# A change to a kernel

A Trainium2 kernel in Tile. Each change is traced through the code before it is run; then its result is given, and at the end why.

## The inputs

From the reference program:

~~~python
D_MODEL = 1024
BATCH = 1
SEQ = 256
DEPTH = 2
HEAD_DIM = 64
N_HEADS = D_MODEL // HEAD_DIM
N_HEADS_A = N_HEADS // 2
N_HEADS_B = N_HEADS - N_HEADS_A
WIDTH_A = N_HEADS_A * HEAD_DIM
WIDTH_B = N_HEADS_B * HEAD_DIM
CHUNK = 128
Q_BLOCK = 128
CONV_WIDTH = 3
CONV_DIM = D_MODEL
D_FF = ((8 * D_MODEL // 3 + 127) // 128) * 128
MACARON_WEIGHT = 0.5
N_SUB = 3
N_EVEN = (DEPTH + 1) // 2
N_ODD = DEPTH // 2
EPS = 1e-6
kernel_name = "hybrid_gmlp_stickbreak_shortconv_macaron_adaln"
_drawn_inputs = setup_inputs
def setup_inputs(seed: int = 0) -> dict:
    key = jax.random.key(seed)
    ks = jax.random.split(key, 18)
    f32 = jnp.float32
    D = D_MODEL
    def nrm(k, shape, fan_in):
        return jax.random.normal(k, shape, f32) * (fan_in ** -0.5)
    return {
        "x": jax.random.normal(ks[0], (BATCH, SEQ, D), f32),
        "c": jax.random.normal(ks[1], (BATCH, D), f32),
        "mod_w": nrm(ks[2], (DEPTH, D, 3 * N_SUB * D), D) * 0.5,
        "mod_b": 0.02 * jax.random.normal(ks[3], (DEPTH, 3 * N_SUB * D), f32),
        "norm_g": 1.0 + 0.02 * jax.random.normal(ks[4], (DEPTH, N_SUB, D), f32),
        "ffn_w_gate": nrm(ks[5], (DEPTH, 2, D, D_FF), D),
        "ffn_w_up": nrm(ks[6], (DEPTH, 2, D, D_FF), D),
        "ffn_w_down": nrm(ks[7], (DEPTH, 2, D_FF, D), D_FF),
        "hy_w_in": nrm(ks[8], (N_EVEN, D, 2 * WIDTH_A + 3 * WIDTH_B), D),
        "hy_w_out": nrm(ks[9], (N_EVEN, WIDTH_A + WIDTH_B, D), WIDTH_A + WIDTH_B),
        "gm_vnorm_g": 1.0 + 0.02 * jax.random.normal(ks[10], (N_EVEN, WIDTH_A), f32),
        "gm_w_s": nrm(ks[11], (N_EVEN, N_HEADS_A, CHUNK, CHUNK), CHUNK),
        "gm_b_s": 1.0 + 0.02 * jax.random.normal(ks[12], (N_EVEN, N_HEADS_A, CHUNK), f32),
        "sc_w_in": nrm(ks[13], (N_ODD, D, 3 * CONV_DIM), D),
        "sc_conv_w": nrm(ks[14], (N_ODD, CONV_WIDTH, CONV_DIM), CONV_WIDTH),
        "sc_w_out": nrm(ks[15], (N_ODD, CONV_DIM, D), CONV_DIM),
        "final_norm_g": 1.0 + 0.02 * jax.random.normal(ks[16], (D,), f32),
    }
def setup_inputs(seed=0):
    import zlib
    import numpy as np
    out = dict(_drawn_inputs(seed))
    spreads = {}
    factors = {'norm_g': 3.909, 'gm_vnorm_g': 8.0, 'gm_b_s': 8.0, 'final_norm_g': 2.86}
    for name, (base, spread) in spreads.items():
        noise = np.random.default_rng([zlib.crc32(name.encode()), seed]).standard_normal(out[name].shape)
        drawn = base * np.exp(spread * noise) if base else spread * noise
        out[name] = __import__('jax').numpy.asarray(drawn.astype(out[name].dtype))
    for name, factor in factors.items():
        out[name] = (out[name] * factor).astype(out[name].dtype)
    return out
~~~

## The kernel

This version passes the check below. Parts that the changes do not touch are left out, as marked.

~~~python
from contextlib import ExitStack
import concourse.bass as bass
import concourse.tile as tile
from concourse import mybir
from concourse._compat import with_exitstack
from concourse.masks import make_identity
F32 = mybir.dt.float32
F32R = mybir.dt.float32r
AF = mybir.ActivationFunctionType
ALU = mybir.AluOpType
AX = mybir.AxisListType
P = 128
D = 1024
S = 256
NC = D // P
D_FF = 2816
NFP = D_FF // 256
HD = 64
EPS = 1e-6
NS = 3
XC = S + 2
RAW = 4
HALF = 8
MRAW = 2
LEAD = 5
WARM = (6, 14, 24)
RK = 4
LOW = 3
SLACK = 200.0
AHEAD = 4
class Pace:
    HOP = 120.0
    def __init__(self):
        self.pe = self.dve = self.act = self.pool = self.dma = 0.0
        self.seen = {}
        self.rings = {}
    @staticmethod
    def span(ap):
        pitch = ap.ap[0][0]
        lo = ap.offset % pitch if pitch else ap.offset
        return ap.tensor.name, lo, lo + 1 + sum(abs(st) * (n - 1) for st, n in ap.ap[1:])
    def after(self, engine, ins, outs):
        t = 0.0
        for aps, reads in ((ins, False), (outs, True)):
            for ap in aps:
                name, lo, hi = self.span(ap)
                for (a, b, write, who), when in self.seen.get(name, {}).items():
                    if (write or reads) and a < hi and lo < b:
                        t = max(t, when if who == engine else when + self.HOP)
        return t
    def op(self, engine, cost, ins, outs):
        end = max(getattr(self, engine), self.after(engine, ins, outs)) + cost
        setattr(self, engine, end)
        for aps, write in ((ins, False), (outs, True)):
            for ap in aps:
                name, lo, hi = self.span(ap)
                self.seen.setdefault(name, {})[(lo, hi, write, engine)] = end
        return end
    def put(self, ap, when):
        name, lo, hi = self.span(ap)
        self.seen.setdefault(name, {})[(lo, hi, True, "")] = when
    def last(self, ap):
        return max(self.seen.get(ap.tensor.name, {"": 0.0}).values())
    def ring(self, key, bufs, ap):
        r = self.rings.setdefault(key, [])
        if len(r) >= bufs:
            self.put(ap, self.last(r[-bufs]))
        r.append(ap)
@with_exitstack
def trunk(ctx: ExitStack, tc: tile.TileContext, x, c, mod_w, cols,
# ... lines 71 to 73 left out
    const = ctx.enter_context(tc.tile_pool(name="const", bufs=1))
    rawp = ctx.enter_context(tc.tile_pool(name="raw", bufs=RAW))
    mrawp = ctx.enter_context(tc.tile_pool(name="mraw", bufs=MRAW))
    hip = ctx.enter_context(tc.tile_pool(name="hi", bufs=HALF))
    lop = ctx.enter_context(tc.tile_pool(name="lo", bufs=HALF))
    work = ctx.enter_context(tc.tile_pool(name="work", bufs=2))
    mix = ctx.enter_context(tc.tile_pool(name="mix", bufs=1))
    psg = ctx.enter_context(tc.tile_pool(name="psg", bufs=4, space=bass.MemoryType.PSUM))
    psd = ctx.enter_context(tc.tile_pool(name="psd", bufs=4, space=bass.MemoryType.PSUM))
    ctx.enter_context(tc.manual_schedule())
    clk = Pace()
    def free(ap):
        n = 1
        for d in ap.shape[1:]:
            n *= d
        return n
    def new(pool, tag, name, bufs, shape=(P, S), dtype=F32):
        t = pool.tile(list(shape), dtype, tag=tag, name=name, bufs=bufs)
        clk.ring((id(pool), tag), bufs, t)
        return t
    def gbank(name):
        return new(psg, "g", name, 4, (P, 512))
    def dbank(name):
        return new(psd, "d", name, 4, (P, 512))
    def mm(out_, lhsT, rhs, start, stop):
        n = free(rhs)
        clk.op("pe", max(109.0, n / 2.4 + 2.4) if rhs.dtype == F32R else max(215.0, n / 0.6), [lhsT, rhs], [out_])
        return nc.tensor.matmul(out=out_, lhsT=lhsT, rhs=rhs, start=start, stop=stop, skip_group_check=True)
    def tp(out_, in_, idn):
        clk.op("pe", 110.0, [in_, idn], [out_])
        nc.tensor.transpose(out=out_, in_=in_, identity=idn)
    state = {"on": False, "filling": False}
    def fill_dve(ins, outs):
        if not state["on"] or state["filling"]:
# ... lines 108 to 110 left out
        while True:
# ... lines 112 to 115 left out
            else:
                break
        state["filling"] = False
    def fill_act(ins, outs):
        if not state["on"] or state["filling"]:
            return
        state["filling"] = True
        t = clk.after("act", ins, outs) + 100
        while can_h() and hi_start() + 950 <= t:
            split_hi()
        state["filling"] = False
    def aps(*xs):
        return [x for x in xs if hasattr(x, "tensor")]
    def tt(out_, a, b, op):
        fill_dve([a, b], [out_])
        nc.vector.tensor_tensor(out=out_, in0=a, in1=b, op=op)
        return clk.op("dve", free(out_) / 0.96 + 70, [a, b], [out_])
    def ts(out_, a, s1, s2, op0, op1=None):
        kw = dict(op1=op1) if op1 is not None else {}
        fill_dve(aps(a, s1, s2), [out_])
        nc.vector.tensor_scalar(out=out_, in0=a, scalar1=s1, scalar2=s2, op0=op0, **kw)
        return clk.op("dve", free(out_) / 1.92 + 75, aps(a, s1, s2), [out_])
    def stt(out_, a, s, b, op0, op1):
        fill_dve(aps(a, s, b), [out_])
        nc.vector.scalar_tensor_tensor(out=out_, in0=a, scalar=s, in1=b, op0=op0, op1=op1)
        return clk.op("dve", free(out_) / 0.96 + 130, aps(a, s, b), [out_])
    def copy_v(out_, in_):
        fill_dve([in_], [out_])
        nc.vector.tensor_copy(out=out_, in_=in_)
        return clk.op("dve", free(out_) / 0.96 + 70, [in_], [out_])
    def dot_v(src, dst, scale, init):
        ins = [src, cond] + aps(scale, init)
        fill_dve(ins, [dst, src])
        nc.vector.tensor_tensor_reduce(out=src, in0=src, in1=cond, scale=scale, scalar=init, op0=ALU.mult,
                                       op1=ALU.add, accum_out=dst)
        return clk.op("dve", free(src) / 0.96 + 130, ins, [dst, src])
    def sum_v(out_, in_):
        fill_dve([in_], [out_])
        nc.vector.tensor_reduce(out=out_, in_=in_, axis=AX.X, op=ALU.add)
        return clk.op("dve", free(in_) / 0.96 + 70, [in_], [out_])
    def act(out_, in_, func, **kw):
        extra = aps(kw.get("bias"), kw.get("scale"), kw.get("accum_out"))
        fill_act([in_] + extra, [out_])
        nc.scalar.activation(out=out_, in_=in_, func=func, **kw)
        return clk.op("act", free(out_) * 0.833 + 92 * (1 + len(extra)), [in_] + extra, [out_])
    def cp(out_, in_):
        fill_act([in_], [out_])
        nc.scalar.copy(out=out_, in_=in_)
        return clk.op("act", free(out_) * 0.833 + 92, [in_], [out_])
    def mul(out_, in_, m):
        fill_act([in_] + aps(m), [out_])
        nc.scalar.mul(out=out_, in_=in_, mul=m)
        return clk.op("act", free(out_) * 0.833 + 185, [in_] + aps(m), [out_])
    def table(name):
        clk.act += 1285.0
        nc.scalar.preload_act_table_set(name)
    def mul_p(out_, a, b):
        nc.gpsimd.tensor_tensor(out=out_, in0=a, in1=b, op=ALU.mult)
        return clk.op("pool", free(out_) * 2.0 + 100, [a, b], [out_])
    def keep_if(t, pattern, cmp, mult=-1):
        nc.gpsimd.affine_select(out=t, in_=t, pattern=pattern, base=0, channel_multiplier=mult, compare_op=cmp,
                                fill=0.0)
        return clk.op("pool", free(t) * 1.0 + 110, [t], [t])
    rows_c = const.tile([8, P], F32, name="rows_c")
    nc.sync.dma_start(out=rows_c, in_=c.rearrange("b (r p) -> (b r) p", p=P))
    xT = const.tile([P, NC, S], F32, name="xT")
    for i in range(2):
        nc.sync.dma_start(out=xT[:, 4 * i:4 * i + 4, :], in_=x[:, 4 * i:4 * i + 4, :])
        clk.put(xT[:, 4 * i:4 * i + 4, :], 3600.0 + 1300 * i)
    G0, FG, CW, VG, MB = 0, 48, 56, 80, 84
    cols_sb = const.tile([P, 228], F32, name="cols_sb")
    nc.sync.dma_start(out=cols_sb, in_=cols)
    clk.put(cols_sb, 5500.0)
    cols_a = cols_sb[:, 0:MB]
    cols_b = cols_sb[:, MB:MB + 144].rearrange("p (l r) -> p l r", l=2)
    clk.put(rows_c, 2300.0)
    clk.dma = 5500.0
    ident = const.tile([P, P], F32, name="ident")
    make_identity(nc, ident)
    ones = const.tile([P, 1], F32, name="ones")
    nc.vector.memset(ones, 1.0)
    eps_t = const.tile([P, 1], F32, name="eps_t")
    nc.vector.memset(eps_t, EPS)
    mean_w = const.tile([P, P], F32, name="mean_w")
    nc.gpsimd.memset(mean_w, 1.0 / D)
    neg1 = const.tile([P, P], F32, name="neg1")
    nc.gpsimd.memset(neg1, -1.0)
    negtri = const.tile([P, P], F32, name="negtri")
    nc.gpsimd.memset(negtri, -1.0)
    keep_if(negtri, [[-1, P]], ALU.is_ge, 1)
    cond = const.tile([P, D], F32, name="cond")
    units = []
    order = []
    raws, ready, raw_free = {}, {}, {}
    his, los, h_done = {}, {}, {}
    used = {}
    q = dict(load=0, h=0, l=0, take=0)
    left = {}
    def add_unit(name, pieces, width=1024):
        units.append((name, pieces))
        left[len(units) - 1] = 2
        return len(units) - 1, width
    def add_halves(*us):
        for half in range(2):
            for u, width in us:
                order.append((u, half, width))
    def colunit(w, c0, name):
        return add_unit(name, [(0, 2048, 8, w[:, c0:c0 + 256].rearrange("(k p) n -> p k n", p=P))])
    def rowunit(w, r0, name):
        return add_unit(name, [(0, 2048, 2, w[r0:r0 + 256, :].rearrange("(k p) n -> p k n", p=P))])
    def load():
        u = q["load"]
        name, pieces = units[u]
        raw = new(rawp, "raw", "w_" + name, RAW, (P, 2048))
        for c0, n, k, src in pieces:
            dst = raw[:, c0:c0 + n]
            nc.sync.dma_start(out=dst if k is None else dst.rearrange("p (k n) -> p k n", k=k), in_=src)
            clk.dma = max(clk.dma, clk.last(raw) if raw.tensor.name in clk.seen else 0.0) + n * 1.42
        raws[u], ready[u] = raw, clk.dma + 2000.0
        clk.put(raw, ready[u])
        q["load"] += 1
    def can_load():
        u = q["load"]
        return u < len(units) and (u < RAW or u - RAW in raw_free)
    slots = {}
    extra = {"on": False, "end": 0, "held": 0}
    def slot():
        busy = {k for j, k in slots.items() if j not in used}
        n = HALF + 2 if extra["on"] and q["h"] < extra["end"] else HALF - extra["held"]
        last = {}
        for j, k in slots.items():
            last[k] = max(last.get(k, 0.0), used.get(j, 0.0))
        free_ = [(last.get(k, 0.0), k) for k in range(n) if k not in busy]
        return min(free_) if free_ else None
    def can_h():
        j = q["h"]
        return j < len(order) and order[j][0] in raws and j - q["l"] < 3 and slot() is not None
    def hi_start():
        j = q["h"]
        return max(clk.act, ready[order[j][0]], slot()[0] + clk.HOP)
    def half_tile(j, name, lo):
        k = slots[j]
        if k < HALF:
            return new(lop if lo else hip, "lo" if lo else "hi", name, HALF, (P, 1024), F32R)
        return new(mix, (("qT", "kT"), ("wsT", "vb"))[k - HALF][lo], name, 1, (P, 1024), F32R)
    def split_hi():
        j = q["h"]
        u, half, width = order[j]
        slots[j] = slot()[1]
        hi = half_tile(j, f"h_{units[u][0]}_{half}", 0)[:, 0:width]
        h_done[j] = cp(hi, raws[u][:, half * width:(half + 1) * width])
        his[j] = hi
        q["h"] += 1
    def can_l():
        return q["l"] < q["h"]
    def lo_start():
        return max(clk.dve, h_done[q["l"]] + clk.HOP)
    def split_lo():
        j = q["l"]
        u, half, width = order[j]
        lo = half_tile(j, f"l_{units[u][0]}_{half}", 1)[:, 0:width]
        tt(lo, raws[u][:, half * width:(half + 1) * width], his[j].bitcast(F32), ALU.subtract)
        los[j] = lo
        left[u] -= 1
        if left[u] == 0:
            raw_free[u] = clk.dve
            del raws[u]
        q["l"] += 1
    def take():
        j = q["take"]
        q["take"] += 1
        while q["l"] <= j:
            while can_load():
                load()
            if can_h() and q["h"] <= j:
                split_hi()
            else:
                split_lo()
        return j, his.pop(j), los.pop(j)
    mod_cols = {}
    mod_units = [(l, v) for l in range(2) for v in range(9) if l or v > 1]
# ... lines 297 to 299 left out
    def mod_load():
        i = mq["load"]
        l, v = mod_units[i // 4]
        part = i % 4
        raw = new(mrawp, "mraw", f"mw{l}{v}{part}", MRAW, (P, 2, D))
        nc.sync.dma_start(out=raw, in_=mod_w[l, v, 2 * part:2 * part + 2].rearrange("c p k -> p c k"))
        clk.dma = max(clk.dma, clk.last(raw) if raw.tensor.name in clk.seen else 0.0) + 2600.0
        mod_loaded.append((raw, clk.dma + 2000.0))
        clk.put(raw, clk.dma + 2000.0)
        mq["load"] += 1
    def can_mod_load():
        return mq["load"] < 4 * len(mod_units) and (mq["load"] < MRAW or (mq["load"] - MRAW) in mraw_free)
    def can_mod():
        return mq["step"] // 2 < len(mod_loaded)
    def mod_ready():
        return mod_loaded[mq["step"] // 2][1]
    def mod_step():
# ... lines 317 to 319 left out
        if chunk == 0:
            mod_cols[(l, v)] = const.tile([P, NC], F32, name=f"mod{l}{v}")
# ... lines 322 to 334 left out
    def mod_g(l, v):
        g = G0 + (l * 3 + v // 3) * 8
        return cols_a[:, g:g + 8]
    def mod_need(l, v):
        while mq["step"] < 8 * (mod_units.index((l, v)) + 1):
            mod_step()
    deferred = []
    def defer(t, fn):
        i = len(deferred)
        while i and deferred[i - 1][0] > t:
            i -= 1
        deferred.insert(i, (t, fn))
    def run_deferred(force=False):
        while deferred and (force or deferred[0][0] <= clk.pe):
            if state["on"] and can_l() and q["l"] - q["take"] < LOW and lo_start() <= clk.dve + SLACK:
                split_lo()
            else:
                deferred.pop(0)[1]()
    def pump(mods=True):
        run_deferred()
# ... lines 355 to 370 left out
    def mm3(o, wh, wl, xh, xl, start):
        mm(o, wh, xh, start, False)
        mm(o, wh, xl, False, False)
        mm(o, wl, xh, False, True)
    def enter(l, sub):
        mod_need(l, 3 * sub + 1)
        hh = new(mix, "hh", f"hh{l}{sub}", 1, (P, NC, XC), F32R)
        hl = new(mix, "hl", f"hl{l}{sub}", 1, (P, NC, XC), F32R)
        sh = mod_cols[(l, 3 * sub)].unsqueeze(2).to_broadcast([P, NC, 2])
        cp(hh[:, :, S:XC], sh)
        tt(hl[:, :, S:XC], sh, hh[:, :, S:XC].bitcast(F32), ALU.subtract)
        state["h"] = (hh, hl)
        state["a"] = mod_cols[(l, 3 * sub + 1)]
    def scaled_hi(dt):
        hh, hl = state["h"]
        a = state["a"][:, dt:dt + 1]
        mul(hh[:, dt, 0:S], xT[:, dt, :], a)
    def scaled_lo(dt):
        hh, hl = state["h"]
        a = state["a"][:, dt:dt + 1]
        stt(hl[:, dt, 0:S], xT[:, dt, :], a, hh[:, dt, 0:S].bitcast(F32), ALU.mult, ALU.subtract)
    def square(k):
        sq = new(work, "sq", f"sq{k}", 2, (P, 2, S))
        act(sq, xT[:, 2 * k:2 * k + 2, :], AF.Square)
        state["sq", k] = sq
    def square_sum(k):
        if k == 1:
            state["acc"] = new(work, "e1", "sqacc", 4, (P, 2, S))
            tt(state["acc"], state["sq", 0], state["sq", 1], ALU.add)
        elif k > 1:
            acc, sq = state["acc"], state["sq", k]
            if k == 2:
                tt(acc, acc, sq, ALU.add)
                tt(acc[:, 0], acc[:, 0], acc[:, 1], ALU.add)
            else:
                tt(sq[:, 0], sq[:, 0], sq[:, 1], ALU.add)
                tt(acc[:, 0], acc[:, 0], sq[:, 0], ALU.add)
    def newton(ms, y0, out_, m, eps=0.0):
        stt(m, ms, eps, y0, ALU.add, ALU.mult)
        stt(m, m, -0.5, y0, ALU.mult, ALU.mult)
        stt(out_, m, 1.5, y0, ALU.add, ALU.mult)
    def rstd(name):
        pr = dbank("pr_" + name)
        o = pr[:, 0:S]
        mm(o, mean_w, state["acc"][:, 0, :], True, True)
        y0 = new(work, "e1", "y0_" + name, 4)
        m = new(work, "e1", "m_" + name, 4)
        r = new(work, "e1", "r_" + name, 4)
        act(y0, o, AF.Ln, bias=eps_t[:, 0:1])
        t = act(y0, y0, AF.Exp, scale=-0.5)
        defer(t, lambda: newton(o, y0, r, m, EPS))
        return r
    def modulate(l, sub, r, dc, t1s):
        hh, hl = state["h"]
        a = mod_cols[(l, 3 * sub + 1)]
        sh = mod_cols[(l, 3 * sub)]
        for d in (dc, dc + 1):
            if d < NC:
                t1s[d] = new(work, "t1", f"t1{l}{sub}{d}", 4)
                stt(t1s[d], xT[:, d, :], a[:, d:d + 1], r, ALU.mult, ALU.mult)
                act(hh[:, d, 0:S], t1s[d], AF.Identity, bias=sh[:, d:d + 1])
        for d in (dc - 2, dc - 1):
            if d >= 0:
                stt(hl[:, d, 0:S], t1s[d], sh[:, d:d + 1], hh[:, d, 0:S].bitcast(F32), ALU.add, ALU.subtract)
    def unfold(ps, r, name):
        col = new(work, "col", "col" + name, 4, (P, 1))
        copy_v(col, ps[:, S:S + 1])
        t = new(work, "t1", "unf" + name, 4)
        tt(t, ps[:, 0:S], r, ALU.mult)
        return t, col
# ... lines 441 to 456 left out
    def proj_entry(name, l, sub):
# ... lines 458 to 470 left out
        return ps, r
    def down_steps(banks, operand, first):
        ah, al = operand()
        for k in range(2):
            j, wh, wl = take()
            for dt in range(NC):
                mm3(banks[dt // 2][:, (dt % 2) * S:(dt % 2 + 1) * S], wh[:, dt * P:(dt + 1) * P],
                    wl[:, dt * P:(dt + 1) * P], ah[:, k, :], al[:, k, :], first and k == 0 and dt % 2 == 0)
                if dt == 3:
                    pump()
                if dt < NC - 1:
                    yield
            used[j] = clk.pe
            pump()
            yield
    def down(banks, ah, al, first):
        for _ in down_steps(banks, lambda: (ah, al), first):
            pass
    def down_last(banks, ah, al, g, hi, lo):
        parts = [take() for _ in range(2)]
        for b in range(4):
            dts = (2 * b, 2 * b + 1)
            def change(dt, b=b):
                stt(xT[:, dt, :], banks[b][:, (dt % 2) * S:(dt % 2 + 1) * S], g[:, dt:dt + 1], xT[:, dt, :],
                    ALU.mult, ALU.add)
# ... lines 496 to 502 left out
            def update(b=b, dts=dts):
                for dt in dts:
                    change(dt, b)
                if lo is None:
                    hi(b)
                    return
                square(b)
                for dt in dts:
                    hi(dt)
            def finish(b=b):
                square_sum(b)
                for dt in (2 * b, 2 * b + 1):
                    lo(dt)
            defer(clk.pe, update)
            if lo is not None:
                defer(clk.pe + 1400, finish)
            if b == 3:
                for part in parts:
                    used[part[0]] = clk.pe
            pump(mods=False)
    def split_act(src, name):
        ah = new(work, "ah", "ah" + name, 4, (P, 2, S), F32R)
        al = new(work, "al", "al" + name, 4, (P, 2, S), F32R)
        t = cp(ah, src)
        defer(t, lambda: tt(al, src, ah.bitcast(F32), ALU.subtract))
        return ah, al
    def ffn_order(l, i, n0):
        wg, wu, wd = ffn_w_gate[l, i], ffn_w_up[l, i], ffn_w_down[l, i]
        for kind, n in ffn_plan(n0):
            if kind == "gu":
                add_halves(colunit(wg, n * 256, f"g{l}{i}_{n}"), colunit(wu, n * 256, f"u{l}{i}_{n}"))
            else:
                add_halves(rowunit(wd, n * 256, f"d{l}{i}_{n}"))
    def ffn_plan(n0):
        done = 0
        for fp in range(n0, NFP):
            yield "gu", fp
            if fp >= max(n0, 1) + 1:
                for _ in range(min(2, fp - 1 - done)):
                    yield "d", done
                    done += 1
        while done < NFP:
            yield "d", done
            done += 1
    def ffn(l, i, nxt, begun=None):
        sub = 2 * i
        n0 = 0 if begun is None else NS
        acts = {}
        def swiglu_act(t, fp, gates, ups, wait=0.0):
            act_t = new(work, "act", "act" + t, 2, (P, 2, S))
            sgs = []
            def silus():
                for j in range(2):
                    sg = new(work, "sg", f"sg{t}_{j}", 2)
                    src, b = gates(j)
                    t_sg = act(sg, src, AF.Silu, bias=b)
                    sgs.append(sg)
                defer(t_sg, muls)
            def muls():
                for j in range(2):
                    src, col = ups(j)
                    if col is None:
                        tt(act_t[:, j, :], src, sgs[j], ALU.mult)
                    else:
                        stt(act_t[:, j, :], src, col, sgs[j], ALU.add, ALU.mult)
                acts[fp] = split_act(act_t, t)
            defer(clk.pe + wait, silus)
        for fp in range(n0):
            swiglu_act(f"{l}{i}_{fp}", fp, lambda j, fp=fp: (begun[2 * fp + j][:, 0:S], 0.0),
                       lambda j, fp=fp: (begun[2 * fp + j][:, S:2 * S], None), 2600.0 * fp)
        banks = None
        for kind, n in ffn_plan(n0):
            t = f"{l}{i}_{n}"
            if kind == "gu" and n == 0:
                ps, r = proj_entry("pe" + t, l, sub)
                table("silu_and_others")
                def gates(j, ps=ps, r=r, t=t):
                    u, col = unfold(ps[0][j], r, f"g{t}{j}")
                    return u, col[:, 0:1]
                def ups(j, ps=ps, r=r, t=t):
                    u, col = unfold(ps[1][j], r, f"u{t}{j}")
                    return u, col[:, 0:1]
                swiglu_act(t, n, gates, ups)
            elif kind == "gu":
                bank = dbank if n == max(n0, 1) else gbank
                pa = [bank(f"pf{t}_{j}") for j in range(2)]
                proj(2, [[(pa[0][:, 0:S], True), (pa[1][:, 0:S], True)],
                         [(pa[0][:, S:2 * S], False), (pa[1][:, S:2 * S], False)]])
                swiglu_act(t, n, lambda j, pa=pa: (pa[j][:, 0:S], 0.0), lambda j, pa=pa: (pa[j][:, S:2 * S], None))
                if n == NFP - 1:
                    defer(clk.pe, lambda: table("natural_log_exp_and_others"))
            else:
                while n not in acts:
                    run_deferred(True)
                if banks is None:
                    banks = [dbank(f"pd{l}{i}_{b}") for b in range(4)]
                if n < NFP - 1:
                    down(banks, *acts[n], n == 0)
                else:
                    run_deferred(True)
                    mod_need(l, 3 * sub + 2)
                    hi, lo = nxt()
                    down_last(banks, *acts[n], mod_cols[(l, 3 * sub + 2)], hi, lo)
    def hybrid_order():
        w_in, w_out = hy_w_in[0], hy_w_out[0]
        def rows4(c0, part, name):
            return add_unit(name, [(0, 2048, 4, w_in[part * 512:(part + 1) * 512, c0:c0 + 512].rearrange(
                "(k p) n -> p k n", p=P))])
        add_halves(colunit(w_in, 1024, "q0"), colunit(w_in, 1536, "k0"))
        add_halves(colunit(w_in, 1280, "q1"))
        add_halves(colunit(w_in, 1792, "k1"))
        for c0, name in ((512, "v"), (2048, "vb")):
            for part in range(2):
                add_halves(rows4(c0, part, f"{name}{part}"))
        for j in range(2):
            add_halves(colunit(w_in, 256 * j, f"uu{j}"))
        for j in (2, 3, 0, 1):
            add_halves(rowunit(w_out, 256 * j, f"ho{j}"))
    def hybrid(nxt):
        hh, hl = state["h"]
        extra["held"] = 1
        ps0, r = proj_entry("peh", 0, 1)
        def proj_t(ps, width):
            outs = [(ps[:, 0:S], True), (ps[:, S:2 * S], False)]
            parts = None
            for k0 in range(0, NC, width):
                parts = proj(1, [outs], S, range(k0, k0 + width), parts)
                yield
        def proj_n(ps):
            for quarter in range(4):
                j, wh, wl = take()
                for k in range(2):
                    kc = quarter * 2 + k
                    for t in range(2):
                        xh = hh[:, kc, t * P:(t + 1) * P]
                        xl = hl[:, kc, t * P:(t + 1) * P]
                        w1 = wh[:, k * 512:(k + 1) * 512]
                        w2 = wl[:, k * 512:(k + 1) * 512]
                        mm(ps[t], xh, w1, kc == 0, False)
                        mm(ps[t], xh, w2, False, False)
                        mm(ps[t], xl, w1, False, kc == 7)
                    if k == 1:
                        used[j] = clk.pe
                    pump()
                    yield
        def run(gen):
            for _ in gen:
                pass
        qT = new(mix, "qT", "qT", 1, (P, 4, S))
        kT = new(mix, "kT", "kT", 1, (P, 4, S))
        def first_qk():
            for j in range(2):
                u, col = unfold(ps0[0][j], r, f"q{j}")
                ts(qT[:, j, :], u, col[:, 0:1], HD ** -0.5, ALU.add, ALU.mult)
                u, col = unfold(ps0[1][j], r, f"k{j}")
                ts(kT[:, j, :], u, col[:, 0:1], None, ALU.add)
        defer(clk.pe + 4000, first_qk)
        psq = dbank("pq1")
        run(proj_t(psq, 4))
        defer(clk.pe, lambda: act(qT[:, 2:4, :], psq.rearrange("p (j s) -> p j s", j=2), AF.Copy,
                                  scale=HD ** -0.5))
        psk = dbank("pk1")
        run(proj_t(psk, 4))
        defer(clk.pe, lambda: cp(kT[:, 2:4, :], psk.rearrange("p (j s) -> p j s", j=2)))
        wsT = new(mix, "wsT", "wsT", 1, (P, 8, P))
        nc.sync.dma_start(out=wsT, in_=gm_w_s)
        keep_if(wsT, [[0, 8], [1, P]], ALU.is_ge)
        bs_bc = mix.tile([P, 4, P], F32, tag="bs_bc", name="bs_bc")
        bsv = gm_b_s[0].rearrange("(j e) t -> e j t", e=2)
        for e in range(2):
            nc.sync.dma_start(out=bs_bc[64 * e:64 * e + 64, :, :], in_=bsv[e:e + 1].to_broadcast([64, 4, P]))
        v = new(hip, "hi", "v", HALF, (P, 2, 512), F32R).bitcast(F32)
        uT = new(lop, "lo", "uT", HALF, (P, 4, S), F32R).bitcast(F32)
        vs = mix.tile([P, 16], F32, tag="vs", name="vs")
        vl = mix.tile([P, 16], F32, tag="vl", name="vl")
        vy = mix.tile([P, 16], F32, tag="vy", name="vy")
        def gelu_v(pv):
            table("gelu_and_others")
            for t in range(2):
                act(v[:, t, :], pv[t], AF.Gelu)
            vq = [new(work, "e1", f"vq{t}", 4, (P, 512)) for t in range(2)]
            for t in range(2):
                act(vq[t], v[:, t, :], AF.Square)
            t_v = clk.act
            table("natural_log_exp_and_others")
            def norm_v():
                for t in range(2):
                    sum_v(vs[:, 8 * t:8 * t + 8], vq[t].rearrange("p (h d) -> p h d", d=HD))
                ts(vs, vs, 1.0 / HD, EPS, ALU.mult, ALU.add)
                act(vl, vs, AF.Ln)
                defer(act(vy, vl, AF.Exp, scale=-0.5), scale_v)
            def scale_v():
                newton(vs, vy, vl, vs)
                for t in range(2):
                    v3 = v[:, t, :].rearrange("p (h d) -> p h d", d=HD)
                    tt(v3, v3, vl[:, 8 * t:8 * t + 8].to_broadcast([P, 8, HD]), ALU.mult)
            defer(t_v, norm_v)
        pv = [dbank(f"pv{t}") for t in range(2)]
        run(proj_n(pv))
        defer(clk.pe, lambda: gelu_v(pv))
        vb = new(mix, "vb", "vb", 1, (P, 2, 512))
        def fills():
            pvb = [dbank(f"pvb{t}") for t in range(2)]
            yield from proj_n(pvb)
            for t in range(2):
                defer(clk.pe, lambda t=t: cp(vb[:, t, :], pvb[t]))
            for j in range(2):
                pu = dbank(f"pu{j}")
                yield from proj_t(pu, 2)
                defer(clk.pe, lambda j=j, pu=pu: cp(uT[:, 2 * j:2 * j + 2, :],
                                                    pu.rearrange("p (j s) -> p j s", j=2)))
        filler = fills()
        def fill(n):
            for _ in range(n):
                next(filler, None)
        zs, ws, pys, yb = {}, {}, {}, []
        def diag(t):
            tv = t[:, 0:256].rearrange("p (b t) -> p b t", b=2)
            keep_if(tv, [[0, 2], [1, P]], ALU.is_gt)
        def scores(h):
            z = gbank(f"z{h}")
            r0 = 64 * (h % 2)
            qs = qT[r0:r0 + 64, h // 2, :]
            ks = kT[r0:r0 + 64, h // 2, :]
            for i, (s, t) in enumerate(((0, 0), (1, 1), (0, 1))):
                mm(z[:, i * P:(i + 1) * P], ks[:, s * P:(s + 1) * P], qs[:, t * P:(t + 1) * P], i == 0, True)
            zz = z[:, 0:384]
            sp = new(work, "e1", f"sp{h}", 4, (P, 384))
            def chain():
                act(sp, zz, AF.Abs)
                act(sp, sp, AF.Exp, scale=-1.0)
                defer(act(sp, sp, AF.Ln, bias=1.0), softplus)
            def softplus():
                stt(sp, zz, 0.0, sp, ALU.max, ALU.add)
                diag(sp)
                zs[h] = (z, sp)
            defer(clk.pe, chain)
        def tails(h):
            while h not in zs:
                run_deferred(True)
            z, sp = zs.pop(h)
            zz = z[:, 0:384]
            mm(zz, negtri, sp, False, False)
            mm(z[:, 256:384], neg1, sp[:, 128:256], False, True)
            w = new(work, "ah", f"w{h}", 4, (P, 384), F32R).bitcast(F32)
            def weights():
                act(w, zz, AF.Exp)
                diag(w)
                ws[h] = w
            defer(clk.pe, weights)
        def values(h):
            while h not in ws:
                run_deferred(True)
            w = ws.pop(h)
            hp, r0 = h // 2, 64 * (h % 2)
            if h % 2 == 0:
                pys[hp] = (dbank if hp < 2 else gbank)(f"py{hp}")
            py = pys[hp]
            for i, (s, t, src) in enumerate(((0, 0, 0), (0, 1, 2), (1, 1, 1))):
                mm(py[r0:r0 + 64, t * P:(t + 1) * P], vb[:, s, h * HD:(h + 1) * HD], w[:, src * P:(src + 1) * P],
                   i == 0, i == 2)
            if h % 2 == 1:
                if hp % 2 == 0:
                    ah = new(work, "ah", f"yh{hp}", 4, (P, 2, S), F32R)
                    al = new(work, "al", f"yl{hp}", 4, (P, 2, S), F32R)
                    yb.append((ah, al))
                ah, al = yb[-1]
                def keep():
                    defer(cp(ah[:, hp % 2, :], py[:, 0:S]), keep_lo)
                def keep_lo():
                    tt(al[:, hp % 2, :], py[:, 0:S], ah[:, hp % 2, :].bitcast(F32), ALU.subtract)
                defer(clk.pe, keep)
        yas = [new(work, "act", f"ya{j}", 2, (P, 2, S)) for j in range(2)]
        def gating(j):
            pg = dbank(f"pg{j}")
            for i in range(2):
                hp = 2 * j + i
                for e in range(2):
                    for n in range(2):
                        h = 2 * hp + e
                        mm(pg[64 * e:64 * e + 64, i * S + n * P:i * S + (n + 1) * P], v[:, n, h * HD:(h + 1) * HD],
                           wsT[:, h, :], i == 0 and n == 0, True)
            def keep():
                for i in range(2):
                    hp = 2 * j + i
                    bb = bs_bc[:, hp, :].unsqueeze(1).to_broadcast([P, 2, P])
                    stt(yas[j][:, i, :].rearrange("p (n t) -> p n t", n=2),
                        pg[:, i * S:(i + 1) * S].rearrange("p (n t) -> p n t", n=2),
                        cols_a[:, VG + hp:VG + hp + 1], bb, ALU.mult, ALU.add)
            defer(clk.pe, keep)
        split_a = {}
        def gelu_u():
            table("gelu_and_others")
            act(uT, uT, AF.Gelu)
            t_u = clk.act
            table("natural_log_exp_and_others")
            def keep():
                for j in range(2):
                    tt(yas[j], yas[j], uT[:, 2 * j:2 * j + 2, :], ALU.mult)
                    split_a[j] = split_act(yas[j], f"ya{j}")
                    used["v"] = clk.dve
            defer(t_u, keep)
        banks = []
        out_b = None
        for i in range(11):
            if i < 8:
                scores(i)
            fill((3, 3, 2, 1, 2, 1, 2, 1, 1, 1, 1)[i])
            if 0 <= i - 2 < 8:
                tails(i - 2)
            if i == 9:
                defer(clk.pe, gelu_u)
            if i in (5, 6):
                gating(i - 5)
            if i >= 7:
                if i == 7:
                    run(filler)
                    run_deferred(True)
                    banks += [dbank(f"pdh_{b}") for b in range(4)]
                    out_b = down_steps(banks, lambda: yb[0], True)
                for _ in range(4):
                    next(out_b, None)
            if 0 <= i - 3 < 8:
                values(i - 3)
        run(out_b)
        run_deferred(True)
        down(banks, *yb[1], False)
        while 1 not in split_a:
            run_deferred(True)
        extra["end"] = len(order)
        down(banks, *split_a[0], False)
        run_deferred(True)
        mod_need(0, 5)
        hi, lo = nxt()
        down_last(banks, *split_a[1], mod_cols[(0, 5)], hi, lo)
    def conv_order():
        w_in, w_out = sc_w_in[0], sc_w_out[0]
        for j in range(4):
            add_halves(colunit(w_in, 1024 + 256 * j, f"cc{j}"), colunit(w_in, 2048 + 256 * j, f"cx{j}"))
            add_halves(colunit(w_in, 256 * j, f"cb{j}"))
            if j >= 1:
                add_halves(rowunit(w_out, 256 * (j - 1), f"co{j - 1}"))
        add_halves(rowunit(w_out, 768, "co3"))
    def conv(nxt):
        banks = None
        acts = {}
        for j in range(4):
            if j == 0:
                pa, r = proj_entry("pec", 1, 1)
                bank = dbank
            else:
                pa = [gbank(f"pc{j}_{i}") for i in range(2)]
                proj(2, [[(pa[0][:, 0:S], True), (pa[1][:, 0:S], True)],
                         [(pa[0][:, S:2 * S], False), (pa[1][:, S:2 * S], False)]])
                bank = gbank
            y = new(work, "act", f"cy{j}", 2, (P, 2, S))
            def gate_c(j=j, pa=pa, y=y):
                cgs = []
                for i in range(2):
                    cg = new(work, "sg", f"cg{j}_{i}", 2)
                    if j == 0:
                        u, col = unfold(pa[0][i], r, f"c{i}")
                        act(cg, u, AF.Identity, bias=col[:, 0:1])
                    else:
                        cp(cg, pa[i][:, 0:S])
                    cgs.append(cg)
                for i in range(2):
                    dt = 2 * j + i
                    p = new(work, "t1", f"cp{j}_{i}", 4, (P, XC))
                    nc.vector.memset(p[:, 0:2], 0.0)
                    clk.op("dve", 70.0, [], [p[:, 0:2]])
                    if j == 0:
                        u, col = unfold(pa[1][i], r, f"x{i}")
                        stt(p[:, 2:S + 2], u, col[:, 0:1], cgs[i], ALU.add, ALU.mult)
                    else:
                        tt(p[:, 2:S + 2], pa[i][:, S:2 * S], cgs[i], ALU.mult)
                    yi = y[:, i, :]
                    def cw(k):
                        return cols_a[:, CW + 8 * k + dt:CW + 8 * k + dt + 1]
                    ts(yi, p[:, 0:S], cw(0), None, ALU.mult)
                    for k in (1, 2):
                        stt(yi, p[:, k:k + S], cw(k), yi, ALU.mult, ALU.add)
            defer(clk.pe + (4000 if j == 0 else 0), gate_c)
            pb = bank(f"pcb{j}")
            proj(1, [[(pb[:, 0:S], True), (pb[:, S:2 * S], False)]])
            def gate_b(j=j, pb=pb, y=y):
                tt(y, y, pb.rearrange("p (i s) -> p i s", i=2), ALU.mult)
                acts[j] = split_act(y, f"c{j}")
            defer(clk.pe, gate_b)
            if j >= 1:
                while j - 1 not in acts:
                    run_deferred(True)
                if banks is None:
                    banks = [dbank(f"pdc_{b}") for b in range(4)]
                down(banks, *acts[j - 1], j == 1)
        run_deferred(True)
        mod_need(1, 5)
        hi, lo = nxt()
        down_last(banks, *acts[3], mod_cols[(1, 5)], hi, lo)
    def begin(l, sub):
        enter(l, sub)
        return scaled_hi, scaled_lo
    def final():
        state["final"] = [new(mix, tag, tag + "_fin", 1, (P, NC, XC)) for tag in ("hh", "hl")]
        return final_hi, None
    def final_hi(b):
        xg, sq = state["final"]
        def gain(dt, on_act):
            col = cols_a[:, FG + dt:FG + dt + 1]
            if on_act:
                mul(xg[:, dt, 0:S], xT[:, dt, :], col)
            else:
                ts(xg[:, dt, 0:S], xT[:, dt, :], col, None, ALU.mult)
        if b == 3:
            for dt in (6, 7):
                act(sq[:, dt, 0:S], xT[:, dt, :], AF.Square)
                gain(dt - 2, False)
            for dt in (6, 7):
                gain(dt, True)
            return
        act(sq[:, 2 * b:2 * b + 2, 0:S], xT[:, 2 * b:2 * b + 2, :], AF.Square)
        if b < 2:
            for dt in (2 * b, 2 * b + 1):
                gain(dt, True)
        if b > 0:
            o = sq[:, 2 * b - 2, 0:S]
            tt(o, o, sq[:, 2 * b - 1, 0:S], ALU.add)
    ncol = NS * 256
    start_units = [add_unit(f"s{dc}", [(i * ncol, ncol, None, w[0, 0, dc * P:(dc + 1) * P, 0:ncol])
# ... lines 932 to 941 left out
    def start_mod(dc):
# ... lines 943 to 945 left out
        elif dc == MRAW:
            parts = [new(mix, tag, f"mws{dc}" + tag, 1, (P, D)) for tag in ("wsT", "vb")]
        else:
            pool, tag = (hip, "hi") if dc % 2 else (lop, "lo")
            parts = [new(pool, tag, f"mws{dc}_{v}", HALF, (P, D), F32R).bitcast(F32) for v in range(2)]
        for v in (1, 0):
            nc.sync.dma_start(out=parts[v], in_=mod_w[0, v, dc])
# ... lines 953 to 960 left out
    table("natural_log_exp_and_others")
    pw = dbank("pt_warm")
    def warm(n):
        for i in range(n):
            tp(pw[:, 0:P], ident, ident)
    ce = const.tile([8, P], F32, name="ce")
    act(ce, rows_c, AF.Exp, scale=-1.0)
    sel = new(hip, "hi", "sel", HALF, (P, 1024), F32R).bitcast(F32)[0:8].rearrange("p (r m) -> p r m", r=8)
    copy_v(sel, ident[0:8, 0:8].unsqueeze(2).to_broadcast([8, 8, P]))
    ts(ce, ce, 1.0, None, ALU.add)
    nc.vector.reciprocal(ce, ce)
    clk.op("dve", 120.0, [ce], [ce])
# ... lines 973 to 992 left out
    y0, m0, r0 = (new(work, "e1", name, 4) for name in ("y0_start", "m_start", "r_start"))
# ... lines 994 to 996 left out
    def prepare(l):
        bv = cols_b[:, l, :].rearrange("p (s v r) -> p s v r", s=3, v=3)
        gv = cols_a[:, G0 + 24 * l:G0 + 24 * l + 24].rearrange("p (s r) -> p s r", s=3)
        lo_s = 1 - l
        stt(bv[:, lo_s:, 1], bv[:, lo_s:, 1], 1.0, gv[:, lo_s:], ALU.add, ALU.mult)
        for sub in (0, 2):
            ts(bv[:, sub, 2], bv[:, sub, 2], 0.5, None, ALU.mult)
    newton(pr, y0, r0, m0, EPS)
    xnT = [mix.tile([P, 4, S], F32, tag=tag, name="xn" + tag) for tag in ("qT", "kT")]
# ... lines 1006 to 1014 left out
    m_sh = const.tile([P, NC], F32, name="mod00")
    m_a = const.tile([P, NC], F32, name="mod01")
    mod_cols[(0, 0)], mod_cols[(0, 1)] = m_sh, m_a
    def start_col(dc, v):
        one = slice(dc, dc + 1)
        if v:
            dot_v(mws[dc][1], m_a[:, one], cols_a[:, G0 + dc:G0 + dc + 1], cols_b[:, 0, 8 + dc:9 + dc])
        else:
            dot_v(mws[dc][0], m_sh[:, one], 1.0, cols_b[:, 0, one])
    def start_h(dc):
        one = slice(dc, dc + 1)
        t1 = new(work, "t1", f"t1s{dc}", 4)
        act(t1, xnT[dc // 4][:, dc % 4, :], AF.Identity, scale=m_a[:, one], bias=m_sh[:, one])
        cp(hh[:, dc, 0:S], t1)
        return t1
# ... lines 1030 to 1080 left out
    xg, sq = state["final"]
# ... lines 1082 to 1090 left out
    fm = const.tile([P, 2], F32, name="fm")
    fy = const.tile([P, 2], F32, name="fy")
    fr = const.tile([P, 2], F32, name="fr")
# ... lines 1094 to 1108 left out
_OUTS = [((1, 256, 1024), 'float32')]
def _laid_out(i):
    import numpy as np
    def rows(*names):
        return [np.reshape(i[n], (-1, P)) for n in names]
# ... lines 1114 to 1123 left out
def kernel(**inputs):
# ... lines 1125 to 1131 left out
    for name, laid in _laid_out({k: _np.asarray(v) for k, v in inputs.items()}).items():
        a = _np.ascontiguousarray(laid)
        arrays[f"in_{name}_dram"] = a
        args.append(nc.dram_tensor(f"in_{name}_dram", a.shape, _mybir.dt.from_np(a.dtype), kind="ExternalInput").ap())
    for i, (shape, dtype) in enumerate(_OUTS):
        dt = _mybir.dt.from_np(_np.dtype(dtype))
        args.append(nc.dram_tensor(f"out_{i}_dram", shape, dt, kind="ExternalOutput").ap())
# ... lines 1139 to 1143 left out
~~~

## The check

Each version is built for the chip and then run in the instruction-level simulator with its race detector on. The run must end, and the outputs must be finite and agree with the reference within bounds. A version can fail by a data race, a semaphore race, a deadlock, NaN or inf, wrong values, a read of memory that it has not written, or a refusal by the build. The simulator fills memory that was never written with NaN and refuses most reads of bytes that still belong to an earlier tile. Tile gives a tile its slot at its first write; tiles of one tag take their slots in the order in which the code first writes them, while other ready work may be reordered; a deadlock over slots is found when the kernel is built.

## Change 1, to the kernel above

~~~diff
--- before.py
+++ after.py
@@ -198,11 +198,13 @@
     nc.vector.memset(eps_t, EPS)
     mean_w = const.tile([P, P], F32, name="mean_w")
     nc.gpsimd.memset(mean_w, 1.0 / D)
-    neg1 = const.tile([P, P], F32, name="neg1")
-    nc.gpsimd.memset(neg1, -1.0)
-    negtri = const.tile([P, P], F32, name="negtri")
-    nc.gpsimd.memset(negtri, -1.0)
-    keep_if(negtri, [[-1, P]], ALU.is_ge, 1)
+    neg1 = const.tile([P, P], F32R, name="neg1")
+    negtri = const.tile([P, P], F32R, name="negtri")
+    minus = new(lop, "lo", "minus", HALF, (P, 1024), F32R).bitcast(F32)[:, 0:P]
+    nc.gpsimd.memset(minus, -1.0)
+    nc.gpsimd.tensor_copy(out=neg1, in_=minus)
+    keep_if(minus, [[-1, P]], ALU.is_ge, 1)
+    nc.gpsimd.tensor_copy(out=negtri, in_=minus)
     cond = const.tile([P, D], F32, name="cond")
     units = []
     order = []
@@ -650,12 +652,21 @@
                 pass
         qT = new(mix, "qT", "qT", 1, (P, 4, S))
         kT = new(mix, "kT", "kT", 1, (P, 4, S))
+        kT1 = [new(work, "al", f"kT1{k}", 4, (P, 2, S), F32R).bitcast(F32) for k in range(2)]
+        kTs = [[kT[:, 2 * k:2 * k + 2, :] for k in range(2)], kT1]
+        heads = [slice(64 * e, 64 * e + 64) for e in range(2)]
+        for e in range(2):
+            for k in range(2):
+                zeros = kTs[e][k][heads[1 - e]]
+                nc.gpsimd.memset(zeros, 0.0)
+                clk.op("pool", 600.0, [], [zeros])
         def first_qk():
             for j in range(2):
                 u, col = unfold(ps0[0][j], r, f"q{j}")
                 ts(qT[:, j, :], u, col[:, 0:1], HD ** -0.5, ALU.add, ALU.mult)
                 u, col = unfold(ps0[1][j], r, f"k{j}")
-                ts(kT[:, j, :], u, col[:, 0:1], None, ALU.add)
+                for e in range(2):
+                    ts(kTs[e][0][heads[e], j, :], u[heads[e]], col[heads[e], 0:1], None, ALU.add)
         defer(clk.pe + 4000, first_qk)
         psq = dbank("pq1")
         run(proj_t(psq, 4))
@@ -663,7 +674,10 @@
                                   scale=HD ** -0.5))
         psk = dbank("pk1")
         run(proj_t(psk, 4))
-        defer(clk.pe, lambda: cp(kT[:, 2:4, :], psk.rearrange("p (j s) -> p j s", j=2)))
+        def second_k():
+            for e in range(2):
+                cp(kTs[e][1][heads[e]], psk[heads[e]].rearrange("p (j s) -> p j s", j=2))
+        defer(clk.pe, second_k)
         wsT = new(mix, "wsT", "wsT", 1, (P, 8, P))
         nc.sync.dma_start(out=wsT, in_=gm_w_s)
         keep_if(wsT, [[0, 8], [1, P]], ALU.is_ge)
@@ -718,12 +732,11 @@
         zs, ws, pys, yb = {}, {}, {}, []
         def diag(t):
             tv = t[:, 0:256].rearrange("p (b t) -> p b t", b=2)
-            keep_if(tv, [[0, 2], [1, P]], ALU.is_gt)
+            return keep_if(tv, [[0, 2], [1, P]], ALU.is_gt)
         def scores(h):
             z = gbank(f"z{h}")
-            r0 = 64 * (h % 2)
-            qs = qT[r0:r0 + 64, h // 2, :]
-            ks = kT[r0:r0 + 64, h // 2, :]
+            qs = qT[:, h // 2, :]
+            ks = kTs[h % 2][h // 4][:, h // 2 % 2, :]
             for i, (s, t) in enumerate(((0, 0), (1, 1), (0, 1))):
                 mm(z[:, i * P:(i + 1) * P], ks[:, s * P:(s + 1) * P], qs[:, t * P:(t + 1) * P], i == 0, True)
             zz = z[:, 0:384]
@@ -734,17 +747,24 @@
                 defer(act(sp, sp, AF.Ln, bias=1.0), softplus)
             def softplus():
                 stt(sp, zz, 0.0, sp, ALU.max, ALU.add)
-                diag(sp)
-                zs[h] = (z, sp)
+                defer(diag(sp), halves)
+            def halves():
+                sh = new(work, "sq", f"sh{h}", 2, (P, 384), F32R)
+                def rest():
+                    sl = new(work, "sl", f"sl{h}", 2, (P, 384), F32R)
+                    tt(sl, sp, sh.bitcast(F32), ALU.subtract)
+                    zs[h] = (z, sp, sh, sl)
+                defer(cp(sh, sp), rest)
             defer(clk.pe, chain)
         def tails(h):
             while h not in zs:
                 run_deferred(True)
-            z, sp = zs.pop(h)
+            z, sp, sh, sl = zs.pop(h)
             zz = z[:, 0:384]
-            mm(zz, negtri, sp, False, False)
-            mm(z[:, 256:384], neg1, sp[:, 128:256], False, True)
-            w = new(work, "ah", f"w{h}", 4, (P, 384), F32R).bitcast(F32)
+            for part in (sh, sl):
+                mm(zz, negtri, part, False, False)
+                mm(z[:, 256:384], neg1, part[:, 128:256], False, part is sl)
+            w = sp
             def weights():
                 act(w, zz, AF.Exp)
                 diag(w)
@@ -754,12 +774,12 @@
             while h not in ws:
                 run_deferred(True)
             w = ws.pop(h)
-            hp, r0 = h // 2, 64 * (h % 2)
+            hp, c0 = h // 2, S * (h % 2)
             if h % 2 == 0:
                 pys[hp] = (dbank if hp < 2 else gbank)(f"py{hp}")
             py = pys[hp]
             for i, (s, t, src) in enumerate(((0, 0, 0), (0, 1, 2), (1, 1, 1))):
-                mm(py[r0:r0 + 64, t * P:(t + 1) * P], vb[:, s, h * HD:(h + 1) * HD], w[:, src * P:(src + 1) * P],
+                mm(py[:, c0 + t * P:c0 + (t + 1) * P], vb[:, s, hp * P:(hp + 1) * P], w[:, src * P:(src + 1) * P],
                    i == 0, i == 2)
             if h % 2 == 1:
                 if hp % 2 == 0:
@@ -768,9 +788,13 @@
                     yb.append((ah, al))
                 ah, al = yb[-1]
                 def keep():
-                    defer(cp(ah[:, hp % 2, :], py[:, 0:S]), keep_lo)
+                    for e in range(2):
+                        t_h = cp(ah[heads[e], hp % 2, :], py[heads[e], e * S:(e + 1) * S])
+                    defer(t_h, keep_lo)
                 def keep_lo():
-                    tt(al[:, hp % 2, :], py[:, 0:S], ah[:, hp % 2, :].bitcast(F32), ALU.subtract)
+                    for e in range(2):
+                        tt(al[heads[e], hp % 2, :], py[heads[e], e * S:(e + 1) * S],
+                           ah[heads[e], hp % 2, :].bitcast(F32), ALU.subtract)
                 defer(clk.pe, keep)
         yas = [new(work, "act", f"ya{j}", 2, (P, 2, S)) for j in range(2)]
         def gating(j):
@@ -804,26 +828,30 @@
             defer(t_u, keep)
         banks = []
         out_b = None
+        def beside(n):
+            if out_b is None:
+                fill(n)
+            else:
+                for _ in range(3 * n):
+                    next(out_b, None)
         for i in range(11):
+            if i == 8:
+                run(filler)
+                run_deferred(True)
+                banks += [dbank(f"pdh_{b}") for b in range(4)]
+                out_b = down_steps(banks, lambda: yb[0], True)
+            if 0 <= i - 3 < 8:
+                values(i - 3)
+            if i in (5, 6):
+                gating(i - 5)
             if i < 8:
                 scores(i)
-            fill((3, 3, 2, 1, 2, 1, 2, 1, 1, 1, 1)[i])
+            if i == 9:
+                defer(clk.pe, gelu_u)
+            beside(1)
             if 0 <= i - 2 < 8:
                 tails(i - 2)
-            if i == 9:
-                defer(clk.pe, gelu_u)
-            if i in (5, 6):
-                gating(i - 5)
-            if i >= 7:
-                if i == 7:
-                    run(filler)
-                    run_deferred(True)
-                    banks += [dbank(f"pdh_{b}") for b in range(4)]
-                    out_b = down_steps(banks, lambda: yb[0], True)
-                for _ in range(4):
-                    next(out_b, None)
-            if 0 <= i - 3 < 8:
-                values(i - 3)
+            beside(1)
         run(out_b)
         run_deferred(True)
         down(banks, *yb[1], False)
~~~

### Trace

1. Hunks in order.
- H1: `neg1`, `negtri` become F32R, copied on GpSimd from `minus`, a new `lop`/"lo" tile viewed as F32.
- H2: two `kT1` tiles in `work`/"al" (bufs 4); `kTs`, `heads`; four GpSimd zero memsets; `first_qk` writes k in 64-partition halves.
- H3: `second_k` copies `psk` halves.
- H4: `scores` contracts over 128 partitions; `sp` is split into `sh` ("sq", bufs 2) and `sl` (new tag "sl", bufs 2); `tails` issues four F32R matmuls; `w = sp` ("e1").
- H5: `values` writes the whole `py` bank, columns from `c0`; `keep` and `keep_lo` pick halves.
- H6: loop reordered, `beside(1)` twice a trip, `banks` allocated at i == 8.

2. H1. Order on `minus`: memset, copy to `neg1`, `keep_if`, copy to `negtri`. Tile tracks these accesses, so `neg1` is all −1 and `negtri` is the old mask; −1 and 0 are exact. All operands are SBUF, legal for GpSimd. Does `minus` hold a "lo" slot? Its last read is at the start, so it is released. Whether a GpSimd copy may produce F32R, the Trainium skill does not say; this stays a build risk.

3. H2/H3, who writes k. For e=0, zeros go to `kT[64:128, 0:2]` and `kT[64:128, 2:4]`; data goes to `kT[0:64]`, columns 0:2 from `first_qk` and 2:4 from `second_k`. For e=1, zeros go to `kT1[k][0:64]` and data to `[64:128]`. Every byte is written under its own name. Indices: h=0 reads `kTs[0][0][:,0]`, h=3 reads `kTs[1][0][:,1]`, h=7 reads `kTs[1][1][:,1]` with `qT[:,3]`. The other head's q rows meet zeros, so the score is unchanged. In `ts`, input, scalar and output start on the same partition, 0 or 64.

4. The "al" ring. Write order: FFN `al` n=7..10, `kT1_0`, `kT1_1`, `yl0`, `yl2`, then `alya0`, `alya1`. The memsets need FFN slots freed by the earlier `down` calls, which do not depend on them. `kT1` is last read by `scores(7)` at i=7; the `split_act` tiles come after i=9. At most four are live. "ah" loses the `w` tiles, which only relieves it.

5. "sq", "sl", space. `sh{h}` is written after `scores(h)` and read in `tails(h)` at i=h+2. `sh{h+2}` follows `scores(h+2)`; its chain is chain, softplus, halves, several deferred stages long. If `halves` ran inside the first `beside(1)`, before `tails(h)`, a ScalarE copy would wait for matmuls that do not depend on it. "sl" adds 2 × 1536 = 3072 bytes per partition; `sh` fits the 2048-byte "sq" slot. The total cannot be formed from the printed lines.

6. "e1" now holds `sp{h}` from `chain` (trip h) to `values(h)` (start of trip h+3). At trip i, `values(i-3)` precedes `scores(i)`, so sp{i-2}, sp{i-1}, sp{i} are live, with one spare slot. `vq0` and `vq1` are read by `sum_v` in `norm_v`, deferred at `t_v`, ahead of the later `sp` writes. `act(w, zz, AF.Exp)` overwrites `sp` after `cp(sh, sp)` and `tt(sl, sp, ...)`, ordered as write-after-read on one tile.

7. `tails`. Bits are set on `z[:, 0:384]` by the score matmuls, with `start` only at i == 0. The four new matmuls carry `start=False` and add: negtri·(sh+sl) and neg1·(sh+sl)[128:256], the same sum as before.

8. `values`, PSUM flags. Even h: start clears the bank, columns 0:128 are written, 128:256 overwritten (bits clear), then accumulated. Odd h: start clears bits across the whole bank, which the Trainium skill (PSUM — Partial Sum Buffer) says leaves data intact; the even head's group is already finished. Columns 256:512 fill alike. `keep` takes partitions 0:64 of columns 0:256 and partitions 64:128 of columns 256:512, matching `vb[:, s, hp*P:(hp+1)*P]`. `tt` has one PSUM input, on matching partitions.

9. H6, progress of `filler`. It yields 8 times in `proj_n(pvb)`, then 4 per `pu`. The new loop calls `next` twice per trip. Trips 0–2 give 6 calls: kc = 0..5 of `pvb`. The line `defer(clk.pe, lambda t=t: cp(vb[:, t, :], pvb[t]))` runs only on the 9th call, the first `beside(1)` of trip 4. The passing code made 3+3+2+1 = 9 calls before `values(0)` at the end of trip 3, so the count there was exact.

10. Now `values(0)` is traced at the start of trip 3 and `values(1)` at the start of trip 4 (8 calls done). Both read `vb[:, s, 0:128]` as `lhsT`. Does another line write `vb` first? `vb = new(mix, "vb", "vb", 1, (P, 2, 512))` only creates it. `run_deferred(True)` cannot help, since the copy is not yet deferred, and `run(filler)` comes at i == 8. The "vb" tag earlier served `mws{dc}vb` in `start_mod`, a different tile. So the matmuls of `values(0)` read a tile with no writer, holding no slot of its own yet; the bytes belong to an earlier tile or were never written. This holds on every schedule. `pump` is partly left out, but `filler` is local to `hybrid` and advanced only through `fill` and `run`.

11. Is a PSUM slot deadlock met earlier? "d" write order: `pq1`, `pk1`, `pv0`, `pv1`, `pvb0`, `pvb1`, `py0` (trip 3), `pu0` (trip 4), `py1`, `pg0` (trip 5), `pg1`, `pu1` (trip 6), `pdh`. `py0` follows `pv0`, read by `gelu_v`. `py1` follows `pvb0`, whose copy is deferred in trip 4. `pg1` follows `py0`, kept after trip 4; `pu1` follows `pu0`. Each release depends on earlier matmuls only, so no cycle appears. On "g": z7, `py2` (trip 7, written before z7), `py3` at trip 9; z4 is freed by `weights` after trip 6.

12. `yb[0]` at i == 8: both halves come from `values(1)` and `values(3)` (trip 6), flushed by `run_deferred(True)`. `gelu_u` at i == 9 follows `run(filler)`.

13. Weighing. The certain fault is step 10: `vb` is read in trips 3 and 4 before `cp(vb[:, t, :], pvb[t])` is traced. Build risks (GpSimd F32R copies, 3 KiB more SBUF, a builder objection to a tile read before its first write) would come earlier but are not shown by the printed lines. The forecast is a refused read of memory not written under that tile.

Verdict before the run: it reads memory that it has not written, or goes out of bounds (chance of passing: 3 in 100).

### Result

The version read memory that it had not written, or went out of bounds.

~~~text
RuntimeError: Attempt to read data for sbuf tensor vb_2933 (id: 391) accessed memory that's potentially conflicting with
  - l_d00_10_1_2212 (line 91, id: 295)
~~~

## Trying a fix

Step 10 holds: vb_2933 is the tile that values(0) reads at trip 3, after six filler calls of the nine needed to defer its copies. l_d00_10_1_2212 is the earlier occupant of the mix tag "vb", placed by half_tile. The early trips must supply the missing calls.

~~~diff
--- before.py
+++ after.py
@@ -849,8 +849,8 @@
             if i == 9:
                 defer(clk.pe, gelu_u)
-            beside(1)
+            beside(2 if i < 2 else 1)
             if 0 <= i - 2 < 8:
                 tails(i - 2)
-            beside(1)
+            beside(2 if i < 2 else 1)
         run(out_b)
         run_deferred(True)
~~~

Trips 0 and 1 make eight calls; the ninth, before tails(0), defers both vb copies ahead of weights(0), so values(0) finds them traced. The "d" order becomes pvb1, pu0, py0, pu1, py1, pg0, pg1, each freed by earlier work. The filler ends in trip 6, before banks. Tile bytes stay equal. Values or a race in the untested later trips remain the main risk. Chance of passing: 84 in 100.

The patched version passed the check.

The patched loop makes ten filler calls before `values(0)`, and the ninth defers the `vb` copies. The run confirms that this order suffices; it does not prove each count alone, and the patched version was not run on a chip. The patch cures the order. It gives up filler work beside trips 6 and 7, since call 17, the first in trip 6, ends the generator. "The early trips must supply the missing calls" is too strong: calls ahead of `values` at the top of trip 3 could supply some.

## Why change 1 failed

The check's rule decides it: most reads of bytes that still belong to an earlier tile are refused, the matmul read of `vb` among them. Creating `vb` claims no slot, since Tile gives a tile its slot at its first write. The `fill` counts 3+3+2+1 and `values` at the end of the trip protected the original kernel. By the code, a chip would be harmed too: heads 0 and 1 would multiply stale bytes instead of V (not run).

The trace in hindsight. Steps 9 and 10 decided it, and their counts hold: 6 calls before `values(0)`, 8 before `values(1)`, the copy deferred on the 9th.

Step 10 named `mws{dc}vb` as an earlier user of the tag and missed the weight halves that `half_tile` places there. Step 9's account of the original kernel also rests on the deferred copy being flushed before the read, by the left-out `proj` or `pump`, or by a `run_deferred(True)` in `tails` or `values`.

The first result settles the build doubts of steps 2, 5 and 13: the GpSimd F32R copies, the extra 3072 bytes and the read before the first write all built. The patched version leaves those copies and tags unchanged and passes.

To carry over. When a change moves a consumer earlier in a loop or alters how often a generator is advanced, count the `next` calls before the consumer's first read and compare with the call on which the producer's write is emitted or deferred. Where the write is deferred, check also that it is flushed before that read.
